# Encoder layer: forgetting, pooled and memory attention branches, output projection, squared-ReLU MLP

A Trainium2 kernel in raw Bass, and a series of changes to it. Each change is traced through the code, then its result is given.

The float32 operands of the matrix products are split into a high and a low part, and PE sums the three products named by `COMBOS`; ACT writes the high parts and DVE the low ones. SP streams weights through two `w_raw` buffers, counted by `raw_full`, `w_hi`, `w_lo` and `gemm_over`, and the results leave PSUM through `evacuated`. Prompt attention walks units of 128 queries through scores, maximum, exponent, transpose and value product, with two `p` buffers and paired PSUM banks. Sample attention handles one sample per trip and prepares the keys of the next sample meanwhile, four blocks through PSUM banks 0 and 1. Semaphore counts order the engines inside a phase, and `next_phase` separates phases whose buffers share addresses.

## The inputs

The reference program's inputs, by name, type and shape:

~~~text
x_prompt: float32 [1, 1024, 1024]
x_sample: float32 [8, 16, 1024]
mem_prompt: float32 [1, 256, 1024]
cache_fox_k: float32 [1, 8, 512, 8, 64]
cache_fox_v: float32 [1, 8, 512, 8, 64]
cache_fox_logf: float32 [1, 8, 512, 8]
cache_pool: float32 [1, 8, 15, 512]
cache_mem_k: float32 [1, 8, 256, 4, 128]
cache_mem_v: float32 [1, 8, 256, 4, 128]
g_attn: float32 [1, 1024]
w_in: float32 [1, 1024, 5640]
b_f: float32 [1, 8]
w_pool: float32 [1, 4, 128, 128]
s_pool: float32 [1, 512]
g_mem: float32 [1, 1024]
w_mkv: float32 [1, 1024, 1024]
w_br_fox: float32 [1, 512, 1024]
w_br_pool: float32 [1, 512, 1024]
w_br_mem: float32 [1, 512, 1024]
w_out: float32 [1, 1024, 1024]
g_mlp: float32 [1, 1024]
w_up: float32 [1, 1024, 4096]
w_down: float32 [1, 4096, 1024]
g_final: float32 [1024]
~~~

## The kernel

This version passes the check below. Parts that the changes do not touch are left out, as marked.

~~~python
from contextlib import ExitStack
import concourse.bass as bass
from concourse import mybir
ALU = mybir.AluOpType
ACT = mybir.ActivationFunctionType
F32 = mybir.dt.float32
F32R = mybir.dt.float32r
AX_X = mybir.AxisListType.X
ds = bass.ds
P = 128
BIG = 2.0 ** 127
EPS = 1e-6
COMBOS = ((0, 0), (0, 1), (1, 0))
def encoder_program(nc, x_prompt, x_sample, mem_prompt, cache_fox_k, cache_fox_v, cache_fox_logf, cache_pool,
                    cache_mem_k, cache_mem_v, g_attn, w_in, b_f, w_pool, s_pool, g_mem, w_mkv,
                    w_br_fox, w_br_pool, w_br_mem, w_out, g_mlp, w_up, w_down, g_final,
                    y_prompt, y_sample, new_fox_k_p, new_fox_v_p, new_fox_logf_p, new_pool_p, new_mem_k_p,
                    new_mem_v_p, new_fox_k_s, new_fox_v_s, new_fox_logf_s, new_pool_s):
    D = x_prompt.shape[2]
    SEQ = x_prompt.shape[1]
    NB, NQ = x_sample.shape[0], x_sample.shape[1]
    PAST = cache_fox_k.shape[2]
    FH, FD = cache_fox_k.shape[3], cache_fox_k.shape[4]
    MH, MD = cache_mem_k.shape[3], cache_mem_k.shape[4]
    NMEM = mem_prompt.shape[1]
    FW = FH * FD
    PW = cache_pool.shape[3]
    HIST = cache_pool.shape[2]
    DFF = w_up.shape[2]
    KT = D // P
    BT = FW // P
    QT = SEQ // P
    NT = QT + 1
    T = NT * P
    TB = T // 3
    MT = NMEM // P
    ST = PAST // P
    FT = DFF // P
    CH = 4
    NCH = FT // CH
    assert NB * NQ == P and FH * NQ == P and FW == PW == MH * MD == 512 and T == 3 * TB
    C_F = 3 * FW
    C_U = C_F + FH
    C_QM = C_U + PW
    C_G = C_QM + MH * MD
    uses, at = {}, [0, 0]
    for name, n0, n1 in (("forget", 0, 1), ("fox", 2 * BT, BT), ("merge0", KT, KT), ("pool", 2, 2),
                         ("merge1", KT, KT), ("mem", 2 * BT, BT), ("merge2", KT, KT),
                         ("out", KT // 2, KT // 2), ("ffn", NCH * (CH + KT) // 2, NCH * (CH + KT) // 2)):
        uses[name] = tuple(at)
        at[0] += n0
# ... lines 52 to 64 left out
    negc_p = nc.dram_tensor("negc_prompt", (FH // 2, 2 * SEQ), F32, kind="Internal").ap()
    negc_s = nc.dram_tensor("negc_sample", (NB * FH * NQ, PAST + NQ), F32, kind="Internal").ap()
    with ExitStack() as ctx:
        def sem(name):
            return ctx.enter_context(nc.semaphore(name))
        def tensor(scope, name, shape, dt=F32):
            return scope.enter_context(nc.sbuf_tensor(name, shape, dt))
        def parts(scope, name, shape):
            return [tensor(scope, f"{name}_{x}", shape, F32R) for x in ("hi", "lo")]
        ps = ctx.enter_context(nc.psum_tensor("ps", [P, 8, 512], F32))
        def pset(k):
            return ps[:, 3 * k:3 * k + 3, 0:TB]
        A = parts(ctx, "act", [P, KT, T])
        O = parts(ctx, "branch", [P, BT, T])
        w_raw = [tensor(ctx, f"w_raw{k}", [P, KT, P]) for k in range(2)]
        W = [parts(ctx, f"w{k}", [P, KT, P]) for k in range(2)]
# ... lines 81 to 88 left out
        cnt_col = tensor(ctx, "cnt_col", [P, 16])
        small = tensor(ctx, "small", [P, 16])
        MX, NM, SUM, RC = [[small[:, 4 * i + k:4 * i + k + 1] for k in range(2)] for i in range(4)]
        def scoped(build):
            with ExitStack() as scope:
                return build(scope)
        def norm_buffers(scope, tag):
            return dict(x_in=[tensor(scope, f"{tag}_in{k}", [P, D]) for k in range(2)],
                        xs=[tensor(scope, f"{tag}_xs{k}", [P, D]) for k in range(2)],
                        junk=tensor(scope, f"{tag}_sq", [P, D]), g=tensor(scope, f"{tag}_g", [P, D]))
        def forget_buffers(scope):
            return dict(x=tensor(scope, "f_x", [FH, T]), e=tensor(scope, "f_e", [FH, T]),
                        nl=tensor(scope, "f_nl", [FH, T]), zero=tensor(scope, "f_zero", [NB * FH, SEQ]),
                        c=tensor(scope, "f_c", [FH, SEQ]), cs=tensor(scope, "f_cs", [NB * FH, PAST + NQ]),
                        ext=tensor(scope, "f_ext", [NB * FH, PAST + NQ]),
                        cache=tensor(scope, "f_cache", [P, ST, NB * FH]), bf=tensor(scope, "f_b", [FH, 1]),
                        tok=tensor(scope, "f_tok", [P, NT, FH]), m3=tensor(scope, "f_m3", [P, NB, NQ]),
                        m4=tensor(scope, "f_m4", [P, NB, NQ]), cm=tensor(scope, "f_cm", [P, P]))
        def attention_buffers(scope, tag, kv_tiles, keys, bias):
            b = dict(q=parts(scope, f"{tag}_q", [P, T]), k=parts(scope, f"{tag}_k", [P, kv_tiles * P]),
                     kf=tensor(scope, f"{tag}_kf", [P, kv_tiles * P]),
                     vf=tensor(scope, f"{tag}_vf", [P, kv_tiles * P]),
                     ktok=tensor(scope, f"{tag}_ktok", [P, kv_tiles, P]),
                     vtok=tensor(scope, f"{tag}_vtok", [P, kv_tiles, P]),
                     v=parts(scope, f"{tag}_v", [P, kv_tiles, P]),
                     p=[tensor(scope, f"{tag}_p{k}", [P, keys]) for k in range(2)],
                     pt=parts(scope, f"{tag}_pt", [P, keys // P, 2 * P]))
            if bias:
                b["negc"] = tensor(scope, f"{tag}_negc", [P, 2, keys])
            return b
        def sample_buffers(scope, tag, tiles, new):
            heads = FH if new else MH
            b = dict(kraw=tensor(scope, f"{tag}_kraw", [P, tiles, 512]),
                     vraw=tensor(scope, f"{tag}_vraw", [P, tiles, 512]),
                     kt=parts(scope, f"{tag}_kt", [P, 4, tiles * P]),
                     v=parts(scope, f"{tag}_v", [P, tiles, 512]),
                     qpad=parts(scope, f"{tag}_qpad", [P, 4 * (P + NQ * heads // 4)]),
                     p=tensor(scope, f"{tag}_p", [P, tiles * P + NQ]),
                     pt=parts(scope, f"{tag}_pt", [P, tiles + 1, P]),
                     om=tensor(scope, f"{tag}_om", [P, 512]), block=tensor(scope, f"{tag}_block", [P, 512]))
# ... lines 129 to 135 left out
        with ExitStack() as scope:
            QS = parts(scope, "qs", [P, BT, P])
            KS = parts(scope, "ks", [P, BT, P])
            fx = scoped(lambda s: attention_buffers(s, "fox", NT, SEQ, True))
            sf = scoped(lambda s: sample_buffers(s, "foxs", ST, True))
        H = tensor(ctx, "h", [P, KT, T])
        def merge_buffers(scope):
            return dict(gate=tensor(scope, "gate", [P, T]), prod=tensor(scope, "prod", [P, T]))
        mg = scoped(merge_buffers)
        UL = P // NB * 2
        UW = 16 + SEQ + NB * UL
        def pool_buffers(scope):
            return dict(u=[tensor(scope, f"u{k}", [P, UW]) for k in range(3)], pooled=tensor(scope, "pooled", [P, T]),
                        hist=tensor(scope, "pool_hist", [NB * HIST, PW]),
                        wraw=tensor(scope, "wpool_raw", [P, BT, P]), w=parts(scope, "wpool", [P, BT, P]),
                        tail=tensor(scope, "pool_tail", [P, 2, PW]), uf=tensor(scope, "pool_uf", [P, 2 * P]))
        pb = scoped(pool_buffers)
        with ExitStack() as scope:
            MQS = parts(scope, "mqs", [P, BT, P])
            with ExitStack() as inner:
                ME = parts(inner, "memn", [P, KT, NMEM])
# ... lines 157 to 160 left out
        def out_buffers(scope):
            return dict(xt=[tensor(scope, f"xt{k}", [P, T]) for k in range(2)],
                        xtok=[tensor(scope, f"xtok{k}", [P, NT, P]) for k in range(2)],
                        sq=tensor(scope, "h_sq", [P, T]), acc=tensor(scope, "h_acc", [P, T]),
                        ones=tensor(scope, "ones", [P, P]), hn=tensor(scope, "hn", [P, T]))
# ... lines 166 to 178 left out
        evacuated = [sem(f"evacuated{k}") for k in range(2)]
        sp_passed = sem("sp_passed")
        phase_over = sem("phase_over")
        def group(tag, *names):
            return {n: sem(f"{tag}_{n}") for n in names}
        def next_phase(eng, number, wait=True):
            eng.drain().then_inc(phase_over, 1)
            if wait:
                eng.wait_ge(phase_over, 4 * number)
        def load_weights(sp, k, c, src, kt=KT):
            if not (isinstance(c, int) and c == 0):
                sp.wait_ge(w_lo[k], c)
            sp.dma_start(w_raw[k][:, 0:kt, :], src).then_inc(raw_full[k], 16)
        def split_hi(act, k, c, kt=KT):
            act.wait_ge(raw_full[k], 16 * c + 16)
            if not (isinstance(c, int) and c == 0):
                act.wait_ge(gemm_over[k], c)
            nc.scalar.activation(W[k][0][:, 0:kt, :], w_raw[k][:, 0:kt, :], ACT.Copy).then_inc(w_hi[k], 1)
        def split_lo(dve, k, c, kt=KT):
            dve.wait_ge(w_hi[k], c + 1)
            nc.vector.tensor_tensor(W[k][1][:, 0:kt, :], w_raw[k][:, 0:kt, :],
                                    W[k][0][:, 0:kt, :].bitcast(F32), ALU.subtract).then_inc(w_lo[k], 1)
# ... lines 201 to 213 left out
        def norm_sems(tag):
            return {n: [sem(f"{tag}_{n}{k}") for k in range(2)]
                    for n in ("x_in", "squared", "rooted", "recip", "scaled", "turned", "hi")}
        def norm_load(sp, b, s, k, n, src):
            sp.wait_ge(s["scaled"][k], n)
            sp.dma_start(b["x_in"][k][:], src).then_inc(s["x_in"][k], 16)
        def norm_stats(act, b, s, k, n):
            act.wait_ge(s["x_in"][k], 16 * n + 16)
            nc.scalar.activation(b["junk"][:], b["x_in"][k][:], ACT.Square, accum_out=SUM[k]).then_inc(s["squared"][k], 1)
            act.wait_ge(s["squared"][k], n + 1)
            nc.scalar.activation(RC[k], SUM[k], ACT.Sqrt, bias=eps_t[:], scale=1.0 / D).then_inc(s["rooted"][k], 1)
        def norm_scale(dve, b, s, k, n):
            dve.wait_ge(s["rooted"][k], n + 1)
            nc.vector.reciprocal(NM[k], RC[k]).then_inc(s["recip"][k], 1)
            dve.wait_ge(s["recip"][k], n + 1)
            nc.vector.scalar_tensor_tensor(out=b["xs"][k][:], in0=b["x_in"][k][:], scalar=NM[k], in1=b["g"][:],
                                           op0=ALU.mult, op1=ALU.mult).then_inc(s["scaled"][k], 1)
        def norm_turn(pe, b, s, k, n, done):
            pe.wait_ge(s["scaled"][k], n + 1)
            pe.wait_ge(done[k], n)
            for t in range(KT):
                last = nc.tensor.transpose(ps[:, 2 * k + t // 4, (t % 4) * P:(t % 4 + 1) * P],
                                           b["xs"][k][:, t * P:(t + 1) * P], ident[:])
            last.then_inc(s["turned"][k], 1)
        def two_banks(k):
            return ps[:, 2 * k:2 * k + 2, :].rearrange("p a (b c) -> p (a b) c", c=P)
        def norm_hi(act, s, k, n, dst, tok):
            act.wait_ge(s["turned"][k], n + 1)
            nc.scalar.activation(dst[0][:, :, tok], two_banks(k), ACT.Copy).then_inc(s["hi"][k], 1)
        def norm_lo(dve, s, k, n, dst, tok, done):
            dve.wait_ge(s["hi"][k], n + 1)
            nc.vector.tensor_tensor(dst[1][:, :, tok], two_banks(k), dst[0][:, :, tok].bitcast(F32),
                                    ALU.subtract).then_inc(done[k], 1)
        xn_sems = norm_sems("xn")
        xn_done = [sem(f"xn_done{k}") for k in range(2)]
        def mem_use(t):
            return (NT + 1 - t % 2) // 2 + t // 2
        g_in = group("g", "attn", "mem", "mlp", "fin")
        def tile_rows(t):
            return ds(t * P, P)
        at_sems = group("at", "q_hi", "k_hi", "v_hi", "v_lo", "turned", "tokened", "stored", "saved", "negc_in",
                        "s_over", "s_read", "max", "negmax", "exp", "recip", "p_ready", "t_over", "pt_hi", "pt_lo",
                        "pv_over", "o_hi", "o_lo")
        class Shape:
            def __init__(self, buf, base, kv, kv_tiles, heads, causal, scale, q_scale, first=None):
# ... lines 259 to 261 left out
                self.units = [(h, i, (i + 1 if causal else kv_tiles)) for h in range(heads) for i in range(QT)]
                self.groups, n = [], 0
                for _, _, blocks in self.units:
                    g = [(n + x, 4 * x, min(blocks, 4 * x + 4)) for x in range((blocks + 3) // 4)]
                    n += len(g)
                    self.groups.append(g)
                self.n_groups = n
                self.per = len(self.units)
                self.width = kv_tiles * P // 3 if kv_tiles > 3 else kv_tiles * P
                self.blocks = 3 if kv_tiles > 3 else 1
                self.before = {n: 0 if first is None else first.total(n) for n in at_sems}
            def total(self, name):
                of = dict(turned=2, tokened=2, stored=64, negc_in=16, max=0, t_over=self.n_groups, pt_hi=self.n_groups,
                          pt_lo=self.n_groups, pv_over=self.per // 2, o_hi=self.per // 2, o_lo=self.per // 2,
                          q_hi=1, k_hi=1, v_hi=1, v_lo=1, saved=1)
                return BT * of.get(name, self.per)
            def kv_set(self, k):
                return ps[:, 3 * k:3 * k + self.blocks, 0:self.width]
        fox = Shape(fx, uses["fox"], A, NT, 2, True, 1.0, FD ** -0.5)
        mem = Shape(mx, uses["mem"], ME, MT, 1, False, MD ** -0.5, 1.0, fox)
        def blocked(ap, n):
            return ap.rearrange("p (j t) -> p j t", j=n)
        def attend_pe(pe, a, it):
# ... lines 285 to 289 left out
            for k, src, c in ((1, b["kf"], c1 + 1), (0, b["vf"], c0 + 2)):
# ... lines 291 to 294 left out
                last.then_inc(s["turned"], 1)
            pe.wait_ge(s["tokened"], 2 * it + 2 + a.before["tokened"])
            def scores(u):
                h, i, blocks = a.units[u]
                if u >= 2:
                    pe.wait_ge(s["s_read"], a.per * it + u - 1 + a.before["s_read"])
                r = slice(a.rows * h, a.rows * (h + 1))
                for lo in range(0, blocks * P, 512):
                    hi = min(lo + 512, blocks * P)
                    bank = 2 * (u % 2) + lo // 512
                    diag = a.causal and hi == blocks * P
                    for n, (x, y) in enumerate(COMBOS):
                        last = nc.tensor.matmul(ps[:, bank, 0:hi - lo], b["q"][x][r, i * P:(i + 1) * P],
                                                b["k"][y][r, lo:hi], start=(n == 0), stop=(n == 2 and not diag))
                    if diag:
                        last = nc.tensor.matmul(ps[:, bank, hi - lo - P:hi - lo], ident_r[:], causal_r[:],
                                                start=False, stop=True)
                last.then_inc(s["s_over"], 1)
            def turn(u):
                pe.wait_ge(s["p_ready"], a.per * it + u + 1 + a.before["p_ready"])
                for g, b0, b1 in a.groups[u]:
                    if g >= 2:
                        pe.wait_ge(s["pt_lo"], a.n_groups * it + g - 1 + a.before["pt_lo"])
                    for x in range(b0, b1):
                        last = nc.tensor.transpose(ps[:, 4 + g % 2, (x - b0) * P:(x - b0 + 1) * P],
                                                   b["p"][u % 2][:, x * P:(x + 1) * P], ident[:])
                    last.then_inc(s["t_over"], 1)
            def values(u):
                h, i, blocks = a.units[u]
                j = u // 2
                if j == 0:
                    pe.wait_ge(s["v_lo"], it + 1 + a.before["v_lo"])
                pe.wait_ge(s["pt_lo"], a.n_groups * it + a.groups[u][-1][0] + 1 + a.before["pt_lo"])
                if j >= 2:
                    pe.wait_ge(s["o_lo"], a.per // 2 * it + j - 1 + a.before["o_lo"])
                for x in range(blocks):
                    lo = P if a.causal and x == blocks - 1 else 0
                    for n, (y, z) in enumerate(COMBOS):
                        last = nc.tensor.matmul(ps[:, 6 + j % 2, lo:2 * P], b["v"][y][:, x, :],
                                                b["pt"][z][:, x, lo:2 * P],
                                                start=(x == 0 and n == 0), stop=(x == blocks - 1 and n == 2))
                last.then_inc(s["pv_over"], 1)
# ... lines 337 to 345 left out
        def attend_act(act, a, it, saves):
# ... lines 347 to 360 left out
            last.then_inc(s["saved"], 1)
            act.wait_ge(s["tokened"], 2 * it + 2 + a.before["tokened"])
            nc.scalar.activation(b["v"][0][:], b["vtok"][:], ACT.Copy).then_inc(s["v_hi"], 1)
            def exponent(u):
# ... lines 365 to 370 left out
                else:
                    if u >= 2:
                        act.wait_ge(s["t_over"], a.n_groups * it + a.groups[u - 2][-1][0] + 1 + a.before["t_over"])
                    nc.scalar.activation(b["p"][u % 2][:, 0:n], ps[:, 2 * (u % 2), 0:n], ACT.Exp, bias=NM[u % 2],
                                         scale=a.scale, accum_out=SUM[u % 2]).then_inc(s["s_read"], 1)
            def normalise(u):
                n = a.units[u][2] * P
                act.wait_ge(s["recip"], a.per * it + u + 1 + a.before["recip"])
                nc.scalar.activation(b["p"][u % 2][:, 0:n], b["p"][u % 2][:, 0:n], ACT.Copy,
                                     scale=RC[u % 2]).then_inc(s["p_ready"], 1)
            def turned_hi(u):
                if u % 2 == 0 and u:
                    act.wait_ge(s["pv_over"], a.per // 2 * it + u // 2 + a.before["pv_over"])
                for g, b0, b1 in a.groups[u]:
                    act.wait_ge(s["t_over"], a.n_groups * it + g + 1 + a.before["t_over"])
                    nc.scalar.activation(b["pt"][0][:, b0:b1, (u % 2) * P:(u % 2 + 1) * P],
                                         ps[:, 4 + g % 2, 0:(b1 - b0) * P].rearrange("p (x q) -> p x q", q=P),
                                         ACT.Copy).then_inc(s["pt_hi"], 1)
            def output_hi(u):
                h, i, _ = a.units[u]
                j = u // 2
                act.wait_ge(s["pv_over"], a.per // 2 * it + j + 1 + a.before["pv_over"])
                r = slice(a.rows * h, a.rows * (h + 1))
                nc.scalar.activation(O[0][r, it, (i - 1) * P:(i + 1) * P], ps[r, 6 + j % 2, 0:2 * P],
                                     ACT.Copy).then_inc(s["o_hi"], 1)
# ... lines 396 to 405 left out
        def attend_dve(dve, a, it, saves):
# ... lines 407 to 425 left out
            for k, dst, n in ((1, "ktok", 1), (0, "vtok", 2)):
                dve.wait_ge(s["turned"], 2 * it + n + a.before["turned"])
                dve.wait_ge(s["stored"], 16 * (4 if a.causal else 2) * it + a.before["stored"])
                nc.vector.tensor_copy(b[dst][:].rearrange("p (j t) c -> p j (t c)", j=a.blocks),
                                      ps[:, 3 * k:3 * k + a.blocks, 0:last_tiles * P]).then_inc(s["tokened"], 1)
            dve.wait_ge(s["v_hi"], it + 1 + a.before["v_hi"])
            nc.vector.tensor_tensor(b["v"][1][:], b["vtok"][:], b["v"][0][:].bitcast(F32),
                                    ALU.subtract).then_inc(s["v_lo"], 1)
            if a.causal:
                dve.wait_ge(s["negc_in"], 16 * it + 16 + a.before["negc_in"])
            def largest(u):
                h, i, blocks = a.units[u]
                n = blocks * P
                dve.wait_ge(s["s_over"], a.per * it + u + 1 + a.before["s_over"])
                if u >= 2:
                    dve.wait_ge(s["t_over"], a.n_groups * it + a.groups[u - 2][-1][0] + 1 + a.before["t_over"])
                logits = ps[:, 2 * (u % 2):2 * (u % 2) + 2, :].rearrange("p a c -> p (a c)")[:, 0:n]
                if a.causal:
                    nc.vector.memset(small[:, 15:16], 0.0)
                    nc.vector.tensor_tensor_reduce(out=b["p"][u % 2][:, 0:n], in0=logits, in1=b["negc"][:, h, 0:n],
                                                   scale=1.0, scalar=-3.0e38, op0=ALU.add, op1=ALU.max,
                                                   accum_out=MX[u % 2]).then_inc(s["s_read"], 1)
                    dve.wait_ge(s["s_read"], a.per * it + u + 1 + a.before["s_read"])
                else:
                    nc.vector.tensor_reduce(MX[u % 2], logits, AX_X, ALU.max).then_inc(s["max"], 1)
                    dve.wait_ge(s["max"], a.per * it + u + 1 + a.before["max"])
                nc.vector.tensor_scalar(NM[u % 2], MX[u % 2], -a.scale, None, ALU.mult).then_inc(s["negmax"], 1)
            def reciprocal(u):
                done = "exp" if a.causal else "s_read"
                dve.wait_ge(s[done], a.per * it + u + 1 + a.before[done])
                nc.vector.reciprocal(RC[u % 2], SUM[u % 2]).then_inc(s["recip"], 1)
            def turned_lo(u):
                for g, b0, b1 in a.groups[u]:
                    dve.wait_ge(s["pt_hi"], a.n_groups * it + g + 1 + a.before["pt_hi"])
                    cols = slice((u % 2) * P, (u % 2 + 1) * P)
                    nc.vector.tensor_tensor(b["pt"][1][:, b0:b1, cols],
                                            ps[:, 4 + g % 2, 0:(b1 - b0) * P].rearrange("p (x q) -> p x q", q=P),
                                            b["pt"][0][:, b0:b1, cols].bitcast(F32), ALU.subtract).then_inc(s["pt_lo"], 1)
            def output_lo(u):
                h, i, _ = a.units[u]
                j = u // 2
                dve.wait_ge(s["o_hi"], a.per // 2 * it + j + 1 + a.before["o_hi"])
                r = slice(a.rows * h, a.rows * (h + 1))
                cols = slice((i - 1) * P, (i + 1) * P)
                nc.vector.tensor_tensor(O[1][r, it, cols], ps[r, 6 + j % 2, 0:2 * P],
                                        O[0][r, it, cols].bitcast(F32), ALU.subtract).then_inc(s["o_lo"], 1)
# ... lines 472 to 487 left out
            def __init__(self, buf, new, tiles, heads, queries, cache_k, cache_v, scale):
                self.base = 0 if new else NB
                self.s = sample_sems
                self.b, self.new, self.tiles, self.heads, self.q = buf, new, tiles, heads, queries
                self.k_dram, self.v_dram, self.scale = cache_k, cache_v, scale
                self.per = heads // 4
                self.n = tiles * P + (NQ if new else 0)
# ... lines 495 to 544 left out
        def sample_turn(pe, a, i):
            b, s, c = a.b, a.s, i + a.base
            pe.wait_ge(s["p_ready"], c + 1)
            for t in range(a.tiles):
                last = nc.tensor.transpose(ps[:, 4, t * P:(t + 1) * P], b["p"][:, t * P:(t + 1) * P], ident[:])
            if a.new:
                last = nc.tensor.transpose(ps[0:NQ, 5, 0:P], b["p"][:, a.tiles * P:a.n], ident[:])
            last.then_inc(s["pt_over"], 1)
        def sample_values(pe, a, i):
# ... lines 554 to 571 left out
            last.then_inc(s["ot_over"], 1)
        def sample_hi_keys(act, a, i):
            b, s, c = a.b, a.s, i + a.base
            act.wait_ge(s["s_over"], c)
            for j in range(4):
                act.wait_ge(s["kt_over"], 4 * c + j + 1)
                nc.scalar.activation(b["kt"][0][:, j, :], ps[:, j % 2, 0:a.tiles * P], ACT.Copy).then_inc(s["kt_hi"], 1)
        def sample_lo_keys(dve, a, i):
            b, s, c = a.b, a.s, i + a.base
            for j in range(4):
                dve.wait_ge(s["kt_hi"], 4 * c + j + 1)
                nc.vector.tensor_tensor(b["kt"][1][:, j, :], ps[:, j % 2, 0:a.tiles * P],
                                        b["kt"][0][:, j, :].bitcast(F32), ALU.subtract).then_inc(s["kt_lo"], 1)
        def sample_pad(dve, a, i):
            b, s, c = a.b, a.s, i + a.base
            dve.wait_ge(s["s_over"], c)
            for x in range(2):
                w = P + NQ * a.per
                for h in range(a.per):
                    r = slice(P // a.per * h, P // a.per * (h + 1))
                    dst = b["qpad"][x][r, :].rearrange("p (j w) -> p j w", w=w)[:, :, h * NQ:(h + 1) * NQ]
                    last = nc.vector.tensor_copy(dst, a.q[x][r, :, ds(i * NQ, NQ)].bitcast(F32))
                last.then_inc(s["q_pad"], 1)
        def sample_pe(pe, a, i, more):
            sample_scores(pe, a, i)
            if more:
                sample_turn_keys(pe, a, i + 1)
            sample_turn(pe, a, i)
            sample_values(pe, a, i)
        def sample_act(act, a, i, more):
            b, s, c = a.b, a.s, i + a.base
            act.wait_ge(s["negmax"], c + 1)
            src = b["p"][:, 0:a.n] if a.new else ps[:, 2, 0:a.n]
            nc.scalar.activation(b["p"][:, 0:a.n], src, ACT.Exp, bias=NM[0], scale=a.scale,
                                 accum_out=SUM[0]).then_inc(s["exp"], 1)
            act.wait_ge(s["recip"], c + 1)
            nc.scalar.activation(b["p"][:, 0:a.n], b["p"][:, 0:a.n], ACT.Copy, scale=RC[0]).then_inc(s["p_ready"], 1)
            act.wait_ge(s["pv_over"], c)
            act.wait_ge(s["v_in"], 16 * c + 16)
            last = nc.scalar.activation(b["v"][0][:], b["vraw"][:], ACT.Copy)
            if a.new:
                act.wait_ge(s["vn_in"], 16 * c + 16)
                last = nc.scalar.activation(b["vn"][0][:], b["vnraw"][:], ACT.Copy)
            last.then_inc(s["v_hi"], 1)
            if more:
                sample_hi_keys(act, a, i + 1)
            act.wait_ge(s["pt_over"], c + 1)
            last = nc.scalar.activation(b["pt"][0][:, 0:a.tiles, :],
                                        ps[:, 4, 0:a.tiles * P].rearrange("p (t q) -> p t q", q=P), ACT.Copy)
            if a.new:
                last = nc.scalar.activation(b["pt"][0][0:NQ, a.tiles, :], ps[0:NQ, 5, 0:P], ACT.Copy)
            last.then_inc(s["pt_hi"], 1)
            act.wait_ge(s["ot_over"], c + 1)
            nc.scalar.activation(O[0][:, :, ds(SEQ + i * NQ, NQ)],
                                 ps[:, 7, 0:4 * NQ].rearrange("p (j q) -> p j q", q=NQ), ACT.Copy).then_inc(s["o_hi"], 1)
        def sample_dve(dve, a, i, more):
            b, s, c = a.b, a.s, i + a.base
            if a.new:
                dve.wait_ge(s["bias_in"], 16 * c + 16)
                new = b["bias"][:, a.tiles * P:a.n]
                nc.vector.tensor_tensor(new, new, mask_new[:], ALU.add).then_inc(s["masked"], 1)
                dve.wait_ge(s["masked"], c + 1)
                dve.wait_ge(s["s_over"], c + 1)
                dve.wait_ge(s["pt_over"], c)
                logits = ps[:, 2:4, :].rearrange("p a c -> p (a c)")[:, 0:a.n]
                nc.vector.memset(small[:, 15:16], 0.0)
                nc.vector.tensor_tensor_reduce(out=b["p"][:, 0:a.n], in0=logits, in1=b["bias"][:], scale=1.0,
                                               scalar=-3.0e38, op0=ALU.add, op1=ALU.max,
                                               accum_out=MX[0]).then_inc(s["s_read"], 1)
                dve.wait_ge(s["s_read"], c + 1)
            else:
                dve.wait_ge(s["s_over"], c + 1)
                nc.vector.tensor_reduce(MX[0], ps[:, 2, 0:a.n], AX_X, ALU.max).then_inc(s["s_read"], 1)
                dve.wait_ge(s["s_read"], c + 1)
            nc.vector.tensor_scalar(NM[0], MX[0], -a.scale, None, ALU.mult).then_inc(s["negmax"], 1)
            dve.wait_ge(s["exp"], c + 1)
            nc.vector.reciprocal(RC[0], SUM[0]).then_inc(s["recip"], 1)
            dve.wait_ge(s["v_hi"], c + 1)
            last = nc.vector.tensor_tensor(b["v"][1][:], b["vraw"][:], b["v"][0][:].bitcast(F32), ALU.subtract)
            if a.new:
                last = nc.vector.tensor_tensor(b["vn"][1][:], b["vnraw"][:], b["vn"][0][:].bitcast(F32), ALU.subtract)
            last.then_inc(s["v_lo"], 1)
            if more:
                sample_lo_keys(dve, a, i + 1)
                sample_pad(dve, a, i + 1)
            dve.wait_ge(s["pt_hi"], c + 1)
            last = nc.vector.tensor_tensor(b["pt"][1][:, 0:a.tiles, :],
                                           ps[:, 4, 0:a.tiles * P].rearrange("p (t q) -> p t q", q=P),
                                           b["pt"][0][:, 0:a.tiles, :].bitcast(F32), ALU.subtract)
            if a.new:
                last = nc.vector.tensor_tensor(b["pt"][1][0:NQ, a.tiles, :], ps[0:NQ, 5, 0:P],
                                               b["pt"][0][0:NQ, a.tiles, :].bitcast(F32), ALU.subtract)
            last.then_inc(s["pt_lo"], 1)
            dve.wait_ge(s["pv_over"], c + 1)
            nc.vector.tensor_tensor(b["om"][:], ps[:, 6, :], b["block"][:], ALU.mult).then_inc(s["om"], 1)
            dve.wait_ge(s["o_hi"], c + 1)
            cols = ds(SEQ + i * NQ, NQ)
            nc.vector.tensor_tensor(O[1][:, :, cols], ps[:, 7, 0:4 * NQ].rearrange("p (j q) -> p j q", q=NQ),
                                    O[0][:, :, cols].bitcast(F32), ALU.subtract).then_inc(s["o_lo"], 1)
        def gate_weights(r, n):
            return win[:, :, ds(n * P + (C_G + r * D), P)]
        def merge_sp(sp, r, after):
            c0, c1 = uses[f"merge{r}"]
            with sp.Fori(0, KT - 1) as n:
                load_weights(sp, 1, n + c1, wbr[r][:, :, ds(n * P, P)], BT)
                load_weights(sp, 0, n + (c0 + 1), gate_weights(r, n + 1))
            load_weights(sp, 1, c1 + KT - 1, wbr[r][:, :, D - P:D], BT)
            load_weights(sp, 0, c0 + KT, after)
        def merge_pe(pe, r):
            c0, c1 = uses[f"merge{r}"]
            with pe.Fori(0, KT) as n:
                product(pe, 0, n + c0, A)
                product(pe, 1, n + c1, O, kt=BT)
        def merge_act(act, r):
            c0, c1 = uses[f"merge{r}"]
            with act.Fori(0, KT) as n:
                split_hi(act, 1, n + c1, BT)
                act.wait_ge(gemm_over[0], n + (c0 + 1))
                act.wait_ge(evacuated[1], n + c1)
                nc.scalar.activation(blocked(mg["gate"][:], 3), pset(0), ACT.Sigmoid).then_inc(evacuated[0], 1)
                split_hi(act, 0, n + (c0 + 1))
# ... lines 693 to 709 left out
        ou = group("out", "m_hi", "m_lo", "turned0", "turned1", "xtok_in0", "xtok_in1", "xt", "sq", "acc", "ones",
                   "summed", "rooted", "rstd", "hn", "n_hi", "n_lo")
        ff = group("ffn", "a", "hi", "lo")
        fin = {n: [sem(f"fin_{n}{k}") for k in range(2)] for n in ("turned", "squared", "rooted", "recip", "y", "stored")}
        NLOOP = QT // 2
        HALF = (CH + KT) // 2
        U0, U1 = uses["ffn"]
        def ffn_use(it, j):
            return it * HALF + (uses["ffn"][j % 2] + j // 2)
        block = ctx.enter_context(nc.Block())
        @block.sync
        def _(sp):
# ... lines 722 to 751 left out
            sp.wait_ge(fs["stored"], 32)
            next_phase(sp, 2)
            def attend_sp(a, it, w_k, w_v, after):
                b, s = a.b, a.s
                c0, c1 = it * 2 + a.base[0], it + a.base[1]
                load_weights(sp, 1, c1, w_k)
                if a.causal:
                    sp.wait_ge(s["s_read"], it * a.per + a.before["s_read"])
                load_weights(sp, 0, c0 + 1, w_v)
                if a.causal:
                    sp.dma_start(b["negc"][:].rearrange("p h s -> p (h s)"),
                                 negc_p[it].partition_broadcast(P)).then_inc(s["negc_in"], 16)
                load_weights(sp, 0, c0 + 2, after)
                for n, buf, big, rest in ((1, "ktok", kp_out if a.causal else mk_out, ks_out),
                                          (2, "vtok", vp_out if a.causal else mv_out, vs_out)):
                    sp.wait_ge(s["tokened"], it * 2 + n + a.before["tokened"])
                    if n == 1:
                        sp.sem_inc(sp_passed, 1)
                    tiles = QT if a.causal else MT
                    sp.dma_start(big[:, :, ds(it * P, P)], b[buf][:, 0:tiles, :]).then_inc(s["stored"], 16)
                    if a.causal:
                        sp.dma_start(rest[:, ds(it * P, P)], b[buf][:, QT, :]).then_inc(s["stored"], 16)
            def fox_k_v(it):
                return win[:, :, ds(it * P + FW, P)], win[:, :, ds(it * P + 2 * FW, P)]
            def mem_k_v(it):
                return wmkv[:, :, ds(it * P, P)], wmkv[:, :, ds(it * P + MH * MD, P)]
            with sp.Fori(0, BT - 1) as it:
                attend_sp(fox, it, *fox_k_v(it), win[:, :, ds(it * P + P, P)])
            attend_sp(fox, BT - 1, *fox_k_v(BT - 1), gate_weights(0, 0))
            sp.wait_ge(fox.s["stored"], 64 * BT)
# ... lines 782 to 827 left out
            def ffn_sp(it, after):
                for j in range(1, CH):
                    load_weights(sp, j % 2, ffn_use(it, j), wup[:, :, ds(it * (CH * P) + j * P, P)])
                for j in range(KT):
                    load_weights(sp, j % 2, ffn_use(it, CH + j), wdown[:, ds(it * CH, CH), j * P:(j + 1) * P], CH)
                if after is not None:
                    load_weights(sp, 0, ffn_use(it + 1, 0), after)
            with sp.Fori(0, NCH - 1) as it:
                ffn_sp(it, wup[:, :, ds(it * (CH * P) + CH * P, P)])
            ffn_sp(NCH - 1, None)
            next_phase(sp, 12)
# ... lines 839 to 850 left out
            def then_next(ins):
                step[0] += 1
                ins.then_inc(consts_step, 1)
                pool.wait_ge(consts_step, step[0])
# ... lines 855 to 877 left out
        def _(pe):
# ... lines 879 to 966 left out
            with pe.Fori(0, NCH) as it:
                for j in range(CH):
                    product(pe, j % 2, ffn_use(it, j), A, ready=(ou["n_lo"], 0) if j == 0 else None)
                for j in range(KT):
                    product(pe, j % 2, ffn_use(it, CH + j), O, kt=CH, ready=(ff["lo"], it * CH) if j == 0 else None)
            next_phase(pe, 12)
            for t in range(NT):
# ... lines 974 to 981 left out
        def _(act):
# ... lines 983 to 1077 left out
            for t in range(KT):
                act.wait_ge(ou["hn"], t + 1)
                nc.scalar.activation(A[0][:, t, :], ob["hn" if t % 2 else "acc"][:], ACT.Copy).then_inc(ou["n_hi"], 1)
            def ffn_act(it, more):
                for j in range(CH):
                    split_hi(act, (j + 1) % 2, ffn_use(it, j + 1), KT if j + 1 < CH else CH)
                    act.wait_ge(gemm_over[j % 2], ffn_use(it, j) + 1)
                    act.wait_ge(ff["a"], it * CH + j)
                    nc.scalar.activation(blocked(fb["r"][:], 3), pset(j % 2), ACT.Relu).then_inc(evacuated[j % 2], 1)
                    act.wait_ge(ff["a"], it * CH + (j + 1))
                    if j == 0:
                        for x in range(2):
                            act.wait_ge(gemm_over[x], ffn_use(it, x))
                    nc.scalar.activation(O[0][:, j, :], fb["a"][:], ACT.Copy).then_inc(ff["hi"], 1)
                for j in range(1, KT):
                    split_hi(act, j % 2, ffn_use(it, CH + j), CH)
                if more:
                    split_hi(act, 0, ffn_use(it + 1, 0))
            with act.Fori(0, NCH - 1) as it:
# ... lines 1097 to 1109 left out
        def _(dve):
# ... lines 1111 to 1158 left out
            def sample_first(a):
# ... lines 1160 to 1164 left out
                dve.wait_ge(a.s["q_clear"], first)
                sample_lo_keys(dve, a, 0)
                sample_pad(dve, a, 0)
            sample_first(sfox)
            with dve.Fori(0, NB - 1) as i:
# ... lines 1170 to 1255 left out
                    dve.wait_ge(gemm_over[k], it + (uses["out"][k] + 1))
                    dve.wait_ge(ou["xt"], it * 4 + (2 * k + 2))
                    nc.vector.tensor_tensor(blocked(H[:, it * 2 + k, :], 3), pset(k), blocked(ob["xt"][k][:], 3),
                                            ALU.add).then_inc(evacuated[k], 1)
                    dve.wait_ge(ou["sq"], it * 2 + (k + 1))
                    dve.wait_ge(ou["acc"], it * 2 + k)
                    nc.vector.tensor_tensor(ob["acc"][:], ob["acc"][:], ob["sq"][:], ALU.add).then_inc(ou["acc"], 1)
            dve.wait_ge(ou["rooted"], 1)
            nc.vector.reciprocal(ob["sq"][:], ob["sq"][:]).then_inc(ou["rstd"], 1)
            dve.wait_ge(ou["rstd"], 1)
            dve.wait_ge(consts_in, 32)
            def normalised(t):
                if t >= 2:
                    dve.wait_ge(ou["n_lo"], t - 1)
                nc.vector.scalar_tensor_tensor(out=ob["hn" if t % 2 else "acc"][:], in0=H[:, t, :],
                                               scalar=g_col[:, t:t + 1], in1=ob["sq"][:], op0=ALU.mult,
                                               op1=ALU.mult).then_inc(ou["hn"], 1)
            normalised(0)
            for t in range(KT):
                if t + 1 < KT:
                    normalised(t + 1)
                dve.wait_ge(ou["n_hi"], t + 1)
                dve.wait_ge(ou["hn"], t + 1)
                nc.vector.tensor_tensor(A[1][:, t, :], ob["hn" if t % 2 else "acc"][:], A[0][:, t, :].bitcast(F32),
                                        ALU.subtract).then_inc(ou["n_lo"], 1)
            def ffn_dve(it, more):
                for j in range(CH):
                    split_lo(dve, (j + 1) % 2, ffn_use(it, j + 1), KT if j + 1 < CH else CH)
                    dve.wait_ge(evacuated[j % 2], ffn_use(it, j) + 1)
                    dve.wait_ge(ff["lo"], it * CH + j)
                    nc.vector.tensor_tensor(fb["a"][:], fb["r"][:], fb["r"][:], ALU.mult).then_inc(ff["a"], 1)
                    dve.wait_ge(ff["hi"], it * CH + (j + 1))
                    nc.vector.tensor_tensor(O[1][:, j, :], fb["a"][:], O[0][:, j, :].bitcast(F32),
                                            ALU.subtract).then_inc(ff["lo"], 1)
                for j in range(KT):
                    if j + 1 < KT:
                        split_lo(dve, (j + 1) % 2, ffn_use(it, CH + j + 1), CH)
                    elif more:
                        split_lo(dve, 0, ffn_use(it + 1, 0))
                    dve.wait_ge(gemm_over[j % 2], ffn_use(it, CH + j) + 1)
                    nc.vector.tensor_tensor(blocked(H[:, j, :], 3), pset(j % 2), blocked(H[:, j, :], 3),
                                            ALU.add).then_inc(evacuated[j % 2], 1)
# ... lines 1298 to 1313 left out
_INS = ['x_prompt', 'x_sample', 'mem_prompt', 'cache_fox_k', 'cache_fox_v', 'cache_fox_logf', 'cache_pool',
        'cache_mem_k', 'cache_mem_v', 'g_attn', 'w_in', 'b_f', 'w_pool', 's_pool', 'g_mem', 'w_mkv', 'w_br_fox',
        'w_br_pool', 'w_br_mem', 'w_out', 'g_mlp', 'w_up', 'w_down', 'g_final']
_OUTS = [(1, 1024, 1024), (8, 16, 1024), (1, 1, 1024, 8, 64), (1, 1, 1024, 8, 64), (1, 1, 1024, 8), (1, 1, 15, 512),
         (1, 1, 256, 4, 128), (1, 1, 256, 4, 128), (1, 8, 16, 8, 64), (1, 8, 16, 8, 64), (1, 8, 16, 8), (1, 8, 15, 512)]
def kernel(**inputs):
# ... lines 1320 to 1325 left out
    for name in _INS:
        a = _np.ascontiguousarray(inputs[name])
        arrays[f"in_{name}_dram"] = a
        args.append(nc.dram_tensor(f"in_{name}_dram", a.shape, _mybir.dt.from_np(a.dtype), kind="ExternalInput").ap())
    for i, shape in enumerate(_OUTS):
        args.append(nc.dram_tensor(f"out_{i}_dram", shape, _mybir.dt.float32, kind="ExternalOutput").ap())
# ... lines 1332 to 1335 left out
~~~

## The check

Each version is built for the chip and then run in the instruction-level simulator with its race detector on. The run must end, and the outputs must be finite and agree with the reference within bounds. A version can fail by a data race (a PSUM bank conflict among them), a semaphore race, a deadlock, NaN or inf, wrong values, a read of memory that it has not written, or a refusal by the build. The simulator fills memory that was never written with NaN and refuses most reads of bytes that still belong to an earlier tile.

## Change 1, to the kernel above

~~~diff
--- before.py
+++ after.py
@@ -662,6 +662,9 @@
                 last = nc.vector.tensor_tensor(b["pt"][1][0:NQ, a.tiles, :], ps[0:NQ, 5, 0:P],
                                                b["pt"][0][0:NQ, a.tiles, :].bitcast(F32), ALU.subtract)
             last.then_inc(s["pt_lo"], 1)
+            if more:
+                sample_lo_keys(dve, a, i + 1)
+                sample_pad(dve, a, i + 1)
             dve.wait_ge(s["pv_over"], c + 1)
             nc.vector.tensor_tensor(b["om"][:], ps[:, 6, :], b["block"][:], ALU.mult).then_inc(s["om"], 1)
             dve.wait_ge(s["o_hi"], c + 1)
~~~

`sample_dve` gains a second, identical call of `sample_lo_keys` and `sample_pad` for sample `i + 1`, placed after `pt_lo` is raised, while the earlier call stays. Two things are to be checked: whether the counts of `kt_lo` and `q_pad` match what their waiters expect per sample, and whether `ps[:, j % 2]` still holds key block `j` at each read by `sample_lo_keys`.

`sample_lo_keys` raises `kt_lo` once per key block and `sample_pad` raises `q_pad` once per `x`, so a sample costs 4 and 2 counts. With both calls DVE adds 8 and 4, while `sample_act` still adds 4 to `kt_hi`. A `kt_lo` count no longer names one block of one sample.

Four blocks pass through two banks. In the first call the wait on `kt_hi` for j = 2 is met only when ACT has copied block 2 out of `ps[:, 0]`. The second call at j = 0 therefore subtracts the high part of block 0 from block 2, which gives wrong values.

The writes fail earlier. Both calls write `b["kt"][1][:, j, :]`. The second call's `kt_hi` waits are met already, and DVE's `s_over` and `pt_hi` waits in between count PE and ACT work. Refilling a bank can order the subtractions of blocks 0 and 1, but block 2 has no successor in its bank. Its second write starts with its first not known complete: a data race, raised before any output is compared.

Verdict: it fails with a data race.

Result: the version failed with a data race.

~~~text
RaceCondition: Single-core race (core 0)
WRITE(foxs_kt_lo) without proper synchronization with prior op WRITE(foxs_kt_lo) which is DVE instruction #556, but this WRITE is only synchronized with DVE instructions through #555.
Prior Instruction I-5683 : DVE TensorTensor wait:S[sample_kt_hi]>=R[DVE_tmp_5680] out=[dt.float32r@foxs_kt_lo_set+1024:[[2048, 128], [1, 512]]] in=[dt.float32@ps_set:[[4096, 128], [1, 512]], dt.float32@foxs_kt_hi_set+1024:[[2048, 128], [1, 512]]] op=AluOpType.subtract  update:S[sample_kt_lo]++1
Current Instruction I-5717 : DVE TensorTensor wait:S[sample_kt_hi]>=R[DVE_tmp_5680] out=[dt.float32r@foxs_kt_lo_set+1024:[[2048, 128], [1, 512]]] in=[dt.float32@ps_set:[[4096, 128], [1, 512]], dt.float32@foxs_kt_hi_set+1024:[[2048, 128], [1, 512]]] op=AluOpType.subtract  update:S[sample_kt_lo]++1
~~~

## Change 2, to the kernel above

~~~diff
--- before.py
+++ after.py
@@ -621,6 +621,8 @@
             if a.new:
                 last = nc.scalar.activation(b["pt"][0][0:NQ, a.tiles, :], ps[0:NQ, 5, 0:P], ACT.Copy)
             last.then_inc(s["pt_hi"], 1)
+            if more:
+                sample_hi_keys(act, a, i + 1)
             act.wait_ge(s["ot_over"], c + 1)
             nc.scalar.activation(O[0][:, :, ds(SEQ + i * NQ, NQ)],
                                  ps[:, 7, 0:4 * NQ].rearrange("p (j q) -> p j q", q=NQ), ACT.Copy).then_inc(s["o_hi"], 1)
~~~

`sample_act` gains a second call of `sample_hi_keys` for sample `i + 1`, placed after `pt_hi` is raised, and keeps the first. Two things are to be checked: whether each bank `ps[:, j % 2]` still holds key block `j` whenever `sample_hi_keys` copies it, and whether `kt_hi` reaches `4 * c + j + 1` only once the block that `sample_lo_keys` awaits is written.

The first call for sample `i + 1` copies blocks 0 to 3 out of banks 0 and 1, and its later `kt_over` waits are met only when blocks 2 and 3 stand there. The second call repeats the same waits, all met. At j = 0 it copies `ps[:, 0]`, which holds block 2, into `b["kt"][0][:, 0, :]`.

ACT now adds 8 to `kt_hi` per trip where `sample_lo_keys` counts 4 per sample. After one trip the count is 4 ahead, so all four DVE waits for the next sample pass before its copies.

Bank 0 is where the order breaks first. DVE's subtraction for j = 2 reads `ps[:, 0]` and raises `kt_lo`. Before its second copy ACT waits on `pt_over`, `s_over` and `kt_over`, all raised by PE, and block 2 is the last in bank 0, so no refill orders that subtraction. Both engines can read bank 0 on all partitions at once. The Trainium skill's page "PSUM — Partial Sum Buffer" states that such reads collide and that the hardware does not arbitrate.

Verdict: it fails with a data race.

Result: the version failed with a data race.

~~~text
PsumBankConflict: PSUM bank conflict (core 0): Activation READ(ps) and the earlier DVE READ(ps) both use PSUM bank 0, partitions 0-31, and nothing orders them: the earlier instruction is DVE instruction #556 and engine Activation is only synchronized with DVE instructions through #555. Two engines may not access one 2048-byte PSUM bank within the same 32-partition quadrant at the same time, reads included and whether or not their bytes overlap (here partitions 0-127 on DVE and 0-127 on Activation): the bank is one single-ported RAM per partition and the hardware does not arbitrate. On trn2 the NEFF runs to completion and NRT reports TRAINIUM_NC_ERROR_TYPE_PSUM_COLLISION (NRT_EXEC_COMPLETED_WITH_ERR, code 1004), a colliding read can return corrupted data and a colliding Activation or DVE write is mostly dropped; measured for every pairing of a PE write, an Activation read or write and a DVE read or write in one block, clean across quadrants and across banks. Order the two with a semaphore wait, or put them on different banks. (neuron-cc's scheduler fences such pairs, in a pass concourse does not run; Tile serializes the accesses to each PSUM bank.)
[cut]
~~~

## Change 3, to the kernel above

~~~diff
--- before.py
+++ after.py
@@ -441,7 +441,7 @@
                     dve.wait_ge(s["t_over"], a.n_groups * it + a.groups[u - 2][-1][0] + 1 + a.before["t_over"])
                 logits = ps[:, 2 * (u % 2):2 * (u % 2) + 2, :].rearrange("p a c -> p (a c)")[:, 0:n]
                 if a.causal:
-                    nc.vector.memset(small[:, 15:16], 0.0)
+                    nc.vector.memset(MX[u % 2], 0.0)
                     nc.vector.tensor_tensor_reduce(out=b["p"][u % 2][:, 0:n], in0=logits, in1=b["negc"][:, h, 0:n],
                                                    scale=1.0, scalar=-3.0e38, op0=ALU.add, op1=ALU.max,
                                                    accum_out=MX[u % 2]).then_inc(s["s_read"], 1)
@@ -613,14 +613,14 @@
                 act.wait_ge(s["vn_in"], 16 * c + 16)
                 last = nc.scalar.activation(b["vn"][0][:], b["vnraw"][:], ACT.Copy)
             last.then_inc(s["v_hi"], 1)
-            if more:
-                sample_hi_keys(act, a, i + 1)
             act.wait_ge(s["pt_over"], c + 1)
             last = nc.scalar.activation(b["pt"][0][:, 0:a.tiles, :],
                                         ps[:, 4, 0:a.tiles * P].rearrange("p (t q) -> p t q", q=P), ACT.Copy)
             if a.new:
                 last = nc.scalar.activation(b["pt"][0][0:NQ, a.tiles, :], ps[0:NQ, 5, 0:P], ACT.Copy)
             last.then_inc(s["pt_hi"], 1)
+            if more:
+                sample_hi_keys(act, a, i + 1)
             act.wait_ge(s["ot_over"], c + 1)
             nc.scalar.activation(O[0][:, :, ds(SEQ + i * NQ, NQ)],
                                  ps[:, 7, 0:4 * NQ].rearrange("p (j q) -> p j q", q=NQ), ACT.Copy).then_inc(s["o_hi"], 1)
@@ -634,7 +634,7 @@
                 dve.wait_ge(s["s_over"], c + 1)
                 dve.wait_ge(s["pt_over"], c)
                 logits = ps[:, 2:4, :].rearrange("p a c -> p (a c)")[:, 0:a.n]
-                nc.vector.memset(small[:, 15:16], 0.0)
+                nc.vector.memset(MX[0], 0.0)
                 nc.vector.tensor_tensor_reduce(out=b["p"][:, 0:a.n], in0=logits, in1=b["bias"][:], scale=1.0,
                                                scalar=-3.0e38, op0=ALU.add, op1=ALU.max,
                                                accum_out=MX[0]).then_inc(s["s_read"], 1)
@@ -651,9 +651,6 @@
             if a.new:
                 last = nc.vector.tensor_tensor(b["vn"][1][:], b["vnraw"][:], b["vn"][0][:].bitcast(F32), ALU.subtract)
             last.then_inc(s["v_lo"], 1)
-            if more:
-                sample_lo_keys(dve, a, i + 1)
-                sample_pad(dve, a, i + 1)
             dve.wait_ge(s["pt_hi"], c + 1)
             last = nc.vector.tensor_tensor(b["pt"][1][:, 0:a.tiles, :],
                                            ps[:, 4, 0:a.tiles * P].rearrange("p (t q) -> p t q", q=P),
@@ -662,6 +659,9 @@
                 last = nc.vector.tensor_tensor(b["pt"][1][0:NQ, a.tiles, :], ps[0:NQ, 5, 0:P],
                                                b["pt"][0][0:NQ, a.tiles, :].bitcast(F32), ALU.subtract)
             last.then_inc(s["pt_lo"], 1)
+            if more:
+                sample_lo_keys(dve, a, i + 1)
+                sample_pad(dve, a, i + 1)
             dve.wait_ge(s["pv_over"], c + 1)
             nc.vector.tensor_tensor(b["om"][:], ps[:, 6, :], b["block"][:], ALU.mult).then_inc(s["om"], 1)
             dve.wait_ge(s["o_hi"], c + 1)
@@ -1265,8 +1265,6 @@
             dve.wait_ge(ou["rstd"], 1)
             dve.wait_ge(consts_in, 32)
             def normalised(t):
-                if t >= 2:
-                    dve.wait_ge(ou["n_lo"], t - 1)
                 nc.vector.scalar_tensor_tensor(out=ob["hn" if t % 2 else "acc"][:], in0=H[:, t, :],
                                                scalar=g_col[:, t:t + 1], in1=ob["sq"][:], op0=ALU.mult,
                                                op1=ALU.mult).then_inc(ou["hn"], 1)
@@ -1282,7 +1280,6 @@
                 for j in range(CH):
                     split_lo(dve, (j + 1) % 2, ffn_use(it, j + 1), KT if j + 1 < CH else CH)
                     dve.wait_ge(evacuated[j % 2], ffn_use(it, j) + 1)
-                    dve.wait_ge(ff["lo"], it * CH + j)
                     nc.vector.tensor_tensor(fb["a"][:], fb["r"][:], fb["r"][:], ALU.mult).then_inc(ff["a"], 1)
                     dve.wait_ge(ff["hi"], it * CH + (j + 1))
                     nc.vector.tensor_tensor(O[1][:, j, :], fb["a"][:], O[0][:, j, :].bitcast(F32),
~~~

The change moves next-sample key splits and `sample_pad` after the `pt` splits, points two memsets at `MX`, and drops DVE waits on `n_lo` and `ff["lo"]`. Two things are to be checked: whether `sample_turn_keys` can finish before `sample_turn` raises `pt_over`, and whether DVE reads of `ob["hn"]`, `ob["acc"]` and `fb["a"]` stay ordered before their rewrites.

`sample_pe` runs `sample_turn_keys(pe, a, i + 1)` before `sample_turn(pe, a, i)`. Its four blocks share banks 0 and 1, so block 2 must wait until block 0 is read. ACT and DVE now read block 0 only behind `pt_over` and `pt_hi`, and `pt_over` stands behind those keys on PE. That is a circle, and a fault.

The dropped `n_lo` and `ff["lo"]` waits covered DVE's own reads. ACT's reads are still awaited through `n_hi` and `ff["hi"]`.

An earlier fault lies in `largest`. `MX` is columns 0 and 1 of `small`; the old memset wrote column 15. Now `nc.vector.memset(MX[u % 2], 0.0)` and the next instruction's `accum_out=MX[u % 2]` write one column, with no increment on the memset and no wait between. Prompt attention meets this at its first unit, before the samples whose `sf` buffers overlay `fx`: a data race. The FIFO queue fixes the order in which the two start; nothing makes the second wait until the first write has landed.

Verdict: it fails with a data race.

Result: the version failed with a data race.

~~~text
RaceCondition: Single-core race (core 0)
WRITE(small) without proper synchronization with prior op WRITE(small) which is DVE instruction #54, but this WRITE is only synchronized with DVE instructions through #52.
Prior Instruction I-5271 : DVE Memset wait:S[at_s_over]>=R[DVE_tmp_5268] out=[dt.float32@small_set:[[16, 128], [1, 1]]] mode=Const constant=0 
Current Instruction I-5272 : DVE TENSOR_TENSOR_REDUCE_ADD_MAX out=[dt.float32@fox_p0_set:[[1024, 128], [1, 128]], dt.float32@small_set:[[16, 128], [1, 1]]] in=[dt.float32@ps_set:[[4096, 128], [1, 128]], dt.float32@fox_negc_set:[[2048, 128], [1, 128]], -300000000000000000000000000000000000000, 1] isa_opcode=174 verify=True op_name=TENSOR_TENSOR_REDUCE_ADD_MAX rd1_en=True subdim=0 shape=CustomDveShape.TTSS imm2=0.0 row=1 perf_max=0 stateful=False 
~~~
